# A change to a kernel

A Trainium2 kernel in raw Bass. Each change is traced through the code before it is run; then its result is given, and at the end why.

## The inputs

From the reference program:

~~~python
D_MODEL = 1024
BATCH = 1
SEQ = 256
DEPTH = 1
ATT_HEADS = 16
ATT_KV_HEADS = 2
ATT_HEAD_DIM = 64
WINDOW = 128
ROPE_DIM = ATT_HEAD_DIM // 4
ROPE_THETA = 500000.0
ML_HEADS = 8
ML_QK_DIM = 64
ML_V_DIM = 128
ML_CHUNK = 64
GATE_CAP = 15.0
PEER_HEADS = 8
PEER_KEY_DIM = 128
N_KEYS = 128
N_EXPERTS = N_KEYS * N_KEYS
PEER_TOPK = 16
PEER_TOKEN_BLOCK = 128
EPS = 1e-6
ATT_Q_W = ATT_HEADS * ATT_HEAD_DIM
ATT_KV_W = ATT_KV_HEADS * ATT_HEAD_DIM
ML_QK_W = ML_HEADS * ML_QK_DIM
ML_V_W = ML_HEADS * ML_V_DIM
IN_SPLITS = (ATT_Q_W, ATT_KV_W, ATT_KV_W, ML_QK_W, ML_QK_W, ML_V_W, ML_HEADS, ML_HEADS, ML_V_W, D_MODEL, D_MODEL)
IN_WIDTH = ATT_Q_W + 2 * ATT_KV_W + 2 * ML_QK_W + 2 * ML_V_W + 2 * ML_HEADS + 2 * D_MODEL
SB_HEADS = 8
SB_HEAD_DIM = 64
SB_WIDTH = SB_HEADS * SB_HEAD_DIM
Q_BLOCK = 128
HG_HEADS = 4
HG_KEY_DIM = 128
HG_VAL_DIM = 128
HG_KEY_WIDTH = HG_HEADS * HG_KEY_DIM
HG_WIDTH = HG_HEADS * HG_VAL_DIM
HG_CHUNK = 64
MIX_WIDTH = SB_WIDTH + HG_WIDTH
def setup_inputs(seed=0):
    out = dict(first_inputs(seed))
    for name, value in second_inputs(seed + 1).items():
        if name != "x":
            out[name + "_2"] = value
    return out
def setup_inputs(seed=0):
    import zlib
    import numpy as np
    out = dict(_drawn_inputs(seed))
    spreads = {}
    factors = {'ml_i_bias': 8.0,
     'q_norm_gain': 6.15,
     'k_norm_gain': 6.124,
     'attn_sinks': 28.399,
     'ml_out_norm_gain': 3.222,
     'norm1_g_2': 4.511,
     'q_norm_g_2': 25.824,
     'k_norm_g_2': 27.954,
     'lb_table_2': 3.214,
     'hg_norm_g_2': 8.0,
     'norm2_g_2': 13.508}
    for name, (base, spread) in spreads.items():
        noise = np.random.default_rng([zlib.crc32(name.encode()), seed]).standard_normal(out[name].shape)
        drawn = base * np.exp(spread * noise) if base else spread * noise
        out[name] = __import__('jax').numpy.asarray(drawn.astype(out[name].dtype))
    for name, factor in factors.items():
        out[name] = (out[name] * factor).astype(out[name].dtype)
    return out
~~~

## The kernel

This version passes the check below. Parts that the changes do not touch are left out, as marked.

~~~python
from contextlib import ExitStack
import numpy as np
import concourse.bass as bass
from concourse import mybir
F32 = mybir.dt.float32
R32 = mybir.dt.float32r
U32 = mybir.dt.uint32
I32 = mybir.dt.int32
ALU = mybir.AluOpType
ACT = mybir.ActivationFunctionType
AX = mybir.AxisListType.X
P = 128
S = 256
NB = S // P
D = 1024
KT = D // P
EPS = 1e-6
NEG = -1e30
AH, AKV, AD = 16, 2, 64
# ... lines 20 to 24 left out
PH, NKEY, TOPK = 8, 128, 16
# ... lines 26 to 43 left out
HGW = HH * HV
FF = -(-8 * D // (3 * 256)) * 256
W2N = 3 * SBW + 2 * HH * HK + 2 * HGW + 2 * D
CW = 512
# ... lines 48 to 53 stand in the diff
TWO_PI_PARTS = (6.28125, 0.0019352436065673828, 6.357301884918343e-08)
MAGIC = 12582912.0
# ... lines 56 to 58 left out
def build(nc, a, out):
    ctx = ExitStack()
    with ctx:
        def sb(name, shape, dt=F32):
            return ctx.enter_context(nc.sbuf_tensor(name, shape, dt))
        made = {}
        def sem(name):
            if name not in made:
                made[name] = ctx.enter_context(nc.semaphore(name))
            return made[name]
        NSMALL = 10
        with ExitStack() as shared:
            rows_w = shared.enter_context(nc.sbuf_tensor("rows_w", [P, 8, 2 * D], F32))
# ... lines 72 to 74 left out
        xres = sb("xres", [P, NB, D])
        with ExitStack() as shared:
            xn = shared.enter_context(nc.sbuf_tensor("xn", [P, NB, D], F32))
        hT_lo = sb("hT_lo", [P, KT, S], R32)
        hT_hi = sb("hT_hi", [P, KT, S], R32)
# ... lines 80 to 82 left out
        ps = ctx.enter_context(nc.psum_tensor("ps", [P, 8, 512], F32))
# ... lines 84 to 86 left out
            def take(self, *shape, dt=F32):
                n = int(np.prod(shape))
                v = (arena_r if dt == R32 else arena)[:, self.at:self.at + n]
                self.at += n
                assert self.at <= 23808, self.at
                if dt not in (F32, R32):
                    v = v.bitcast(dt)
                if len(shape) > 1:
                    names = "abcdef"[:len(shape)]
                    v = v.rearrange(f"p ({' '.join(names)}) -> p {' '.join(names)}",
                                    **{k: s for k, s in zip(names[1:], shape[1:])})
                return v
        ident = sb("ident", [P, P])
        ones = sb("ones", [P, P])
# ... lines 101 to 105 left out
        gcol = sb("gcol", [P, 4, KT])
# ... lines 107 to 109 left out
        ifbias = sb("ifbias", [P, 2, MH])
        pos_i = sb("pos_i", [P, NB], I32)
# ... lines 112 to 119 stand in the diff
        sgm = one.take(KT, S)
        mo = one.take(NB, MH * MV)
# ... lines 122 to 143 left out
        two = Area()
        h2 = two.take(NB, D)
# ... lines 146 to 155 left out
        bp = two.take(PR, TOPK, dt=U32)
        bij = two.take(2, PR * TOPK, dt=U32)
        bijf = two.take(2, PR * TOPK)
        exf = two.take(3, PR * TOPK)
# ... lines 160 to 165 stand in the diff
        wgt = sb("wgt", [P, 2, TOPK])
        diag = sb("diag", [P, 4, P])
        gsum = sb("gsum", [P, 2, PR])
        def at(first, *shape, dt=F32):
            return Area(first).take(*shape, dt=dt)
# ... lines 171 to 175 left out
        hv = at(11264, NB, HGW)
# ... lines 177 to 186 left out
        sg2 = [at(0, KT, S), at(8192, KT, S)]
        osbT_hi = at(3072, SBW // P, S, dt=R32)
        osbT_lo = at(16384, SBW // P, S, dt=R32)
        ohgT = at(20992, NB, HH, P)
        ohgT_hi = at(5120, HGW // P, S, dt=R32)
# ... lines 192 to 199 stand in the diff
        hidden = Area(3072 + 1024)
        hid_hi = hidden.take(4, 2, S, dt=R32)
        hid_lo = hidden.take(4, 2, S, dt=R32)
# ... lines 203 to 206 left out
        eps_col = sb("eps_col", [P, 1])
# ... lines 208 to 222 left out
        rows = sb("rows", [MH, 6, S])
        den = sb("den", [P, 4, NB, MH])
# ... lines 225 to 235 stand in the diff
        w1 = wview(a["w_in"])
        chunks = []
# ... lines 238 to 240 left out
        def add(name, view, done, n=2):
# ... lines 242 to 269 left out
        NPEER = len(chunks)
# ... lines 271 to 274 left out
        N2 = len(chunks)
# ... lines 276 to 278 left out
        NOUT = len(chunks)
# ... lines 280 to 282 left out
        NFFN = len(chunks)
        fg, fu = wview(a["w_ffn_gate_2"]), wview(a["w_ffn_up_2"])
        fd = wview(a["w_ffn_down_2"])
        NFF = FF // S
# ... lines 287 to 291 left out
        ffn_chunk = [n for n in range(NFFN, len(chunks)) if chunks[n][0] == "gate_up"]
        unit = {half: 2 * u for u, half in enumerate(halves)}
        ffn_halves = [half for half in halves if half[0] >= NFFN]
# ... lines 295 to 300 stand in the diff
            for g in range(len(views)):
                per_slot[n % SLOTS, g] = per_slot.get((n % SLOTS, g), 0) + 16
# ... lines 303 to 311 left out
        def upper_parts(act, n, g):
            act.wait_ge(slot_sem(n, g), loads[n, g])
            for u, t, cols in split_units(n, g):
                if u >= 4:
                    act.wait_ge(sem("unit_used"), u - 3)
                act.activation(w_hi[:, u // 2 % 2, t, 0:cols], raw_half(n, g)[:, t, 0:cols], ACT.Copy).then_inc(sem("hi_ready"), 1)
        def lower_parts(pool, n, g):
            for u, t, cols in split_units(n, g):
                pool.wait_ge(sem("hi_ready"), u + 1)
                pool.tensor_tensor(w_lo[:, u // 2 % 2, t, 0:cols], raw_half(n, g)[:, t, 0:cols], w_hi[:, u // 2 % 2, t, 0:cols].bitcast(F32),
                                   ALU.subtract).then_inc(sem("lo_ready"), 1)
# ... lines 323 to 332 left out
        def halves_of(first, last):
            return [(n, g) for n in range(first, last) for g in range(2)]
# ... lines 335 to 357 left out
        def _(sp):
            sp.dma_start(xres[:], a["x"].rearrange("(b p) n -> p b n", p=P)).then_inc(sem("x_loaded"), 16)
            sp.wait_ge(sem("x_loaded"), 16)
            sp.wait_ge(sem("small_loaded"), NSMALL * 16)
            for n, (nm, views) in enumerate(chunks):
                if n == NPEER:
                    sp.wait_ge(sem("x2_ready"), 4)
                    sp.dma_start(sk, a["sub_keys"]).then_inc(sem("sk_loaded"), 16)
                    sp.dma_start(n2row, a["n2row"]).then_inc(sem("sk_loaded"), 16)
                    sp.wait_ge(sem("row_free"), PICKS - TOPK + ARENA_ROWS + 4)
                for g, v in enumerate(views):
                    m = n - SLOTS
                    if m >= 0 and used[m] is not None:
                        if g == 0:
                            sp.wait_ge(sem(used[m][0]), used[m][1])
                    elif m >= 0:
                        for half in (range(g, g + 1) if used[n] is None else range(2)):
                            sp.wait_ge(sem("lo_ready"), unit[m, half] + 2)
                    if nm == "down":
                        to = raw_half(n, g).rearrange("p (r t) c -> p r (t c)", r=2)
                    elif nm in FLAT:
                        to = raw_half(n, g).rearrange("p t c -> p (t c)").rearrange("p (t c) -> p t c", c=CW)
                    elif used[n] is None:
                        to = raw_half(n, g)[:, :, 0:v.shape[2]]
# ... lines 382 to 390 stand in the diff
            def link(ins):
# ... lines 392 to 397 stand in the diff
            pool.memset(ones[:], 1.0)
            pool.memset(mask_band[:], 0.0)
# ... lines 400 to 410 left out
            for n, g in halves_of(0, NW1):
                lower_parts(pool, n, g)
            pool.iota(iota16[:], [[1, TOPK]], base=0, channel_multiplier=0, allow_small_or_imprecise_dtypes=True)
# ... lines 414 to 420 stand in the diff
            pool.affine_select(out=mask_str[:], in_=mask_str[:], compare_op=ALU.is_gt, fill=NEG, base=0,
                               pattern=[[1, P]], channel_multiplier=-1)
# ... lines 423 to 440 left out
            for g in range(NB * PH):
                if g % PR == 0:
                    pool.wait_ge(sem("routed"), g // PR + 1)
                for k in range(TOPK):
                    if g:
                        pool.wait_ge(sem("row_free"), (g - 1) * TOPK + k + 1)
                    elif k == ARENA_ROWS:
                        pool.wait_ge(sem("unit_used"), unit[NPEER - 1, 1] + 2)
                    j = g % PH * TOPK + k
                    pool.indirect_dma_start(pick_row(k, 0, 2 * D), None, a["peer_rows"],
                                            bass.IndirectOffsetOnAxis(ap=idx[:, g // PH, j:j + 1], axis=0)).then_inc(sem(f"row{k}"), 16)
# ... lines 452 to 463 stand in the diff
                act.activation(hT_hi[:, t, :], ps[:, t // 2, (t % 2) * S:(t % 2 + 1) * S], ACT.Copy,
# ... lines 465 to 474 stand in the diff
                dve.wait_ge(sem("sk_loaded"), 32)
                dve.wait_ge(sem("xn_ready"), 2 * NB)
                for b in range(NB):
                    ins = dve.tensor_tensor(h2[:, b, :], xn[:, b, :], n2row, ALU.mult)
                link(ins)
            dve.wait_ge(sem("turned"), KT // 2 * (k + 1))
            for t in range(KT):
                dve.wait_ge(sem("hT_hi_ready"), KT * k + t // 2 * 2 + 2)
                dve.scalar_tensor_tensor(out=hT_lo[:, t, :], in0=ps[:, t // 2, (t % 2) * S:(t % 2 + 1) * S], scalar=gcol[:, k, t:t + 1],
                                         in1=hT_hi[:, t, :].bitcast(F32), op0=ALU.mult, op1=ALU.subtract).then_inc(sem("hT_ready"), 1)
        def norm_pe(pe, k):
            for b in range(NB):
                pe.wait_ge(sem("xn_ready"), NB * k + b + 1)
                for t in range(KT):
                    ins = pe.transpose(ps[:, t // 2, (t % 2) * S + b * P:(t % 2) * S + (b + 1) * P],
                                       xn[:, b, t * P:(t + 1) * P], ident[:])
                    if b == NB - 1 and t % 2:
                        ins.then_inc(sem("turned"), 1)
        @block.tensor
        def _(pe):
            n_half = [0]
            def begin_half(evac, first):
                h = n_half[0]
                if h - first >= LB:
# ... lines 499 to 511 stand in the diff
                                to = bank[:, j * cols:(j + 1) * cols]
                                parts = ((x_hi[:, t, js], hi[:, t, 0:cols]), (x_hi[:, t, js], lo[:, t, 0:cols]), (x_lo[:, t, js], hi[:, t, 0:cols]))
                            else:
                                to = bank[:, j * S:(j + 1) * S]
                                parts = ((hi[:, t, js], x_hi[:, t, :]), (hi[:, t, js], x_lo[:, t, :]), (lo[:, t, js], x_hi[:, t, :]))
                            for e, (still, moving) in enumerate(parts):
                                ins = pe.matmul(to, still, moving, start=(t == 0 and j == 0 and e == 0), stop=(t == KT - 1 and e == 2),
                                                skip_group_check=True)
                    ins.then_inc(sem("unit_used"), 1)
            def half_whole(n, g, src, evac, done, first):
                if g == 0:
                    pe.wait_ge(slot_sem(n, 0), loads[n, 0])
                bank = begin_half(evac, first)
# ... lines 525 to 530 left out
            pe.wait_ge(sem("ident_ready"), 1)
            norm_pe(pe, 0)
            pe.wait_ge(sem("hT_ready"), KT)
# ... lines 534 to 591 left out
            def memory(h):
                if h >= 1:
# ... lines 594 to 597 left out
                    bank = ps[:, 6 + g % 2, :]
# ... lines 599 to 603 left out
                if h < MH:
# ... lines 605 to 609 left out
                    bank = ps[:, 4 + h % 2, :]
# ... lines 611 to 639 left out
            pe.wait_ge(sem("hT_ready"), 2 * KT)
# ... lines 641 to 652 left out
            for r, (n, g) in enumerate(halves_of(NQUERY, NPEER)):
                split_half(n, g, False, begin_half("q_evac", f))
                if r == 0:
                    pe.wait_ge(sem("sk_loaded"), 32)
# ... lines 657 to 662 stand in the diff
                for c in range(2):
                    ins = pe.matmul(acc[:, c, :], ident[:], xres[:, b, c * CW:(c + 1) * CW], start=True, stop=True)
                for p in range(b * PICKS // NB, (b + 1) * PICKS // NB):
                    pe.wait_ge(sem("diag_ready"), p + 1)
                    for c in range(2):
# ... lines 668 to 676 stand in the diff
                for j in range(8):
                    for b in range(NB):
                        ins = pe.transpose(ps[:, 4 + j // 2, (j % 2) * S + b * P:(j % 2) * S + (b + 1) * P],
                                           qk2[:, b, j * P:(j + 1) * P], ident[:])
# ... lines 681 to 715 left out
                    pe.wait_ge(sem("p2_evac"), 8)
# ... lines 717 to 733 left out
            def read(_):
                pe.wait_ge(sem("level_taken"), NLEV + 1)
                pe.wait_ge(sem("p2_evac"), 12)
# ... lines 737 to 745 left out
            def squares(_):
                pe.wait_ge(sem("osq_ready"), NB)
                for b in range(NB):
                    ins = pe.matmul(ps[:, 6 + b, :], ones[:], osq[:, b, :, :], start=True, stop=True)
                ins.then_inc(sem("osq_summed"), 1)
# ... lines 751 to 757 stand in the diff
            pe.wait_ge(sem("osb_split"), BATCHES)
            for v, (x_hi, x_lo) in enumerate(((osbT_hi, osbT_lo), (ohgT_hi, ohgT_lo))):
                if v:
                    pe.wait_ge(sem("ohg_ready"), 1)
                for g in range(2):
                    for u, _, _ in split_units(N2 + v, g):
                        pe.wait_ge(sem("lo_ready"), u + 1)
                        hi, lo = [w[:, u // 2 % 2].rearrange("p a c -> p (a c)").rearrange("p (t c) -> p t c", c=CW) for w in (w_hi, w_lo)]
                        for j in range(4):
                            to = ps[:, 4 * v + 2 * g + j // 2, (j % 2) * S:(j % 2 + 1) * S]
                            js = slice(j * P, (j + 1) * P)
                            for t in range(2 * (u % 2), 2 * (u % 2) + 2):
                                for e, (still, moving) in enumerate(((hi[:, t, js], x_hi[:, t, :]), (hi[:, t, js], x_lo[:, t, :]), (lo[:, t, js], x_hi[:, t, :]))):
                                    ins = pe.matmul(to, still, moving, start=(t == 0 and j % 2 == 0 and e == 0), stop=(t == KU - 1 and e == 2),
# ... lines 772 to 783 stand in the diff
                for u, _, _ in split_units(n, g):
                    j = u % 2
                    pe.wait_ge(sem("lo_ready"), u + 1)
                    hi, lo = [w[:, u // 2 % 2].rearrange("p (r t) c -> p r (t c)", r=2)[:, j, :] for w in (w_hi, w_lo)]
                    for b in range(NB):
                        for e in range(2):
                            h_hi, h_lo = hid_hi[:, c % 4, j, b * P:(b + 1) * P], hid_lo[:, c % 4, j, b * P:(b + 1) * P]
                            es = slice(e * CW, (e + 1) * CW)
# ... lines 792 to 803 stand in the diff
        @block.scalar
        def _(act):
            step = [0]
            def link(ins):
                step[0] += 1
                ins.then_inc(sem("act_step"), 1)
                act.wait_ge(sem("act_step"), step[0])
            for n, (t, v) in enumerate((("gcol", gcol[:]), ("mlgain", mlgain[:]), ("qkgain", qkgain[:]), ("sinks", sinks[:]),
# ... lines 812 to 817 stand in the diff
            def leave1(n, g):
                h = 2 * n + g
                nm = chunks[n][0]
                c = seen[:n].count(nm)
                act.wait_ge(sem("unit_used"), unit[n, g] + 2)
                bank = ps[:, h % LB, :]
# ... lines 824 to 910 left out
            for t in range(KT):
                act.wait_ge(sem("hm_turned"), t // 2 + 1)
                act.activation(hmT_hi[:, t, :], ps[:, 4 + t // 2, (t % 2) * S:(t % 2 + 1) * S], ACT.Copy,
                               scale=mlgain[:, t:t + 1]).then_inc(sem("hmT_hi_ready"), 1)
# ... lines 915 to 917 left out
            def leave_scores(r):
                act.wait_ge(sem("key_scores"), r + 1)
                h = r % NR * PR
                act.activation(scr[r // NR][:, h:h + PR, :, :].rearrange("p h q k -> p q h k"),
                               ps[:, 4 + 2 * (r % 2):6 + 2 * (r % 2), 0:PR * NKEY].rearrange("p q (h k) -> p q h k", h=PR),
                               ACT.Copy).then_inc(sem("scr_ready"), 1)
            for r, (n, g) in enumerate(halves_of(NQUERY, NPEER)):
                act.wait_ge(sem("unit_used"), unit[n, g] + 2)
                act.activation(qpT[:, PR * r:PR * (r + 1), :], ps[:, r % LB, :].rearrange("p (a b) -> p a b", a=PR),
                               ACT.Copy).then_inc(sem("q_evac"), 1)
# ... lines 928 to 932 left out
            def gate_exp(r):
                act.wait_ge(sem("best_shifted"), r + 1)
                x = gates[:, r * PR * TOPK:(r + 1) * PR * TOPK]
                act.activation(x, x, ACT.Exp).then_inc(sem("best_exp"), 1)
            def weights_of(g, k, n):
                o = g % 2
                act.wait_ge(sem("dot_done"), g * TOPK + k + n)
# ... lines 940 to 943 left out
                for i in range(k, k + n):
                    p = g * TOPK + i
# ... lines 946 to 955 stand in the diff
                    act.wait_ge(sem("gates_ready"), g // PR + 1)
                k = 0
                for n in gelu_steps(g):
# ... lines 959 to 971 stand in the diff
                h = 2 * c + g
                act.wait_ge(sem("unit_used"), unit[n, g] + 2)
                bank = ps[:, h % LB, :]
# ... lines 975 to 989 left out
                ins.then_inc(sem("p2_evac"), 1)
            def turn_sb(_):
                act.wait_ge(sem("sb_turned"), 1)
                for j in range(4):
                    ins = act.activation(qkT2[:, 2 * j:2 * j + 2, :], ps[:, 4 + j, :].rearrange("p (a b) -> p a b", a=2), ACT.Copy,
                                         scale=sbgain[:, j // 2:j // 2 + 1])
                ins.then_inc(sem("sbT_ready"), 1)
            def sb_root(_):
                act.wait_ge(sem("sb_ms"), 1)
                act.activation(hst2[:, 1, :, :], hst2[:, 0, :, :], ACT.Sqrt).then_inc(sem("sb_root"), 1)
# ... lines 1000 to 1006 stand in the diff
            def soft(k):
# ... lines 1008 to 1010 left out
                act.activation(e, e, ACT.Exp, scale=-1.0).then_inc(sem("soft_exp"), 1)
            def soft_ln(_):
                act.wait_ge(sem("soft_exp"), BATCHES)
                fz = "p k a b -> p (k a b)"
                act.activation(sp_.rearrange(fz), sp_.rearrange(fz), ACT.Ln, bias=1.0).then_inc(sem("sp_ln"), 1)
            def decay(k):
# ... lines 1017 to 1020 left out
                act.activation(x[:, :, 1, :], x[:, :, 1, :], ACT.Exp).then_inc(sem("diff_exp"), 1)
            def weights(k):
                act.wait_ge(sem("logw_ready"), k + 1)
                act.activation(zm[:, k, :, :], zm[:, k, :, :], ACT.Exp).then_inc(sem("w_ready"), 1)
            def osb(k):
                act.wait_ge(sem("osb_done"), k + 1)
                act.activation(osbT_hi[:, k, :], ps[:, 3, 0:S], ACT.Copy).then_inc(sem("osb_hi"), 1)
            def squares(_):
                act.wait_ge(sem("o_done"), 1)
                for b in range(NB):
                    act.activation(osq[:, b, :, :], ps[:, 4 + b, :].rearrange("p (a b) -> p a b", a=HH), ACT.Square).then_inc(sem("osq_ready"), 1)
            def hg_gate(_):
                act.wait_ge(sem("p2_evac"), 14)
# ... lines 1034 to 1040 stand in the diff
                act.activation(orr, orr, ACT.Exp, scale=-0.5).then_inc(sem("o_scaled"), 1)
            def gates2(_):
                act.wait_ge(sem("p2_evac"), len(halves2))
                for v in range(2):
                    act.activation(sg2[v], sg2[v], ACT.Sigmoid).then_inc(sem("g2_ready"), 1)
            def lb_exp(_):
                act.wait_ge(sem("lb_shifted"), 1)
                act.activation(lbs[:, 1:3, :], lbs[:, 1:3, :], ACT.Exp).then_inc(sem("lb_exp"), 1)
# ... lines 1049 to 1064 left out
            next2 = halves2 + halves_of(N2, N2 + 1)
            for i, (n, g) in enumerate(halves2):
                leave2(n, g)
# ... lines 1068 to 1086 stand in the diff
            def link(ins):
                step[0] += 1
                ins.then_inc(sem("dve_step"), 1)
                dve.wait_ge(sem("dve_step"), step[0])
# ... lines 1091 to 1106 left out
            NH = AH + AKV
            for b in range(NB):
                qk = p1[:, b, 0:NH * AD]
# ... lines 1110 to 1175 left out
            for j in range(4):
                bank = ps[:, 4 + j, :].rearrange("p (h b c) -> p h b c", h=2, b=2)
# ... lines 1178 to 1180 left out
            def mix(k):
# ... lines 1182 to 1184 left out
                    dve.wait_ge(sem("unit_used"), unit[NML, 0] + 2 * (k - 4) + 2)
                bank = ps[:, k % LB, :].rearrange("p (a b) -> p a b", a=2)
# ... lines 1187 to 1195 left out
            mixed = 0
# ... lines 1197 to 1231 left out
                dve.wait_ge(sem("unit_used"), unit[n, g] + 2)
# ... lines 1233 to 1312 left out
            for g in range(NB * PH):
# ... lines 1314 to 1316 left out
                for k in range(TOPK):
                    dve.wait_ge(sem(f"row{k}"), 16 * (g + 1))
                    row = pick_row(k, 0, D)
                    dve.tensor_tensor_reduce(row, row, h2[:, g // PH, :], 1.0, 0.0, ALU.mult, ALU.add,
# ... lines 1321 to 1327 stand in the diff
            dve.wait_ge(sem("lb_exp"), 1)
            link(dve.tensor_tensor(lbs[:, 3, :], lbs[:, 1, :], lbs[:, 2, :], ALU.add))
            link(dve.reciprocal(lbs[:, 4, :], lbs[:, 3, :]))
# ... lines 1331 to 1333 left out
            dve.wait_ge(sem("p2_evac"), 4)
# ... lines 1335 to 1338 left out
            dve.tensor_scalar(hst2[:, 0, :, :], hst2[:, 0, :, :], 1.0 / SD, EPS, ALU.mult, ALU.add).then_inc(sem("sb_ms"), 1)
# ... lines 1340 to 1346 left out
            dve.wait_ge(sem("p2_evac"), 6)
# ... lines 1348 to 1382 left out
            def take(k):
                dve.wait_ge(sem("level_done"), k + 1)
                if k == NLEV:
                    ins = dve.tensor_copy(ATx, ps[:, 6, :].rearrange("p (h t) -> p h t", h=HH))
                else:
                    m = ident[:] if k == 0 else lev_mask[:, k - 1, :]
                    for b in range(NB):
                        ins = dve.copy_predicated(AT[:, b, :, :], m.bitcast(U32).unsqueeze(1).broadcast_to([P, HH, P]),
                                                  ps[:, 6 + b, :].rearrange("p (h t) -> p h t", h=HH))
                ins.then_inc(sem("level_taken"), 1)
                dve.wait_ge(sem("level_taken"), k + 1)
# ... lines 1394 to 1403 left out
            dve.wait_ge(sem("p2_evac"), 8)
# ... lines 1405 to 1449 left out
            for v in range(2):
                dve.wait_ge(sem("g2_ready"), v + 1)
                for k in range(4):
                    if k % 2 == 0:
                        dve.wait_ge(sem("unit_used"), unit[N2 + v, k // 2] + 2)
# ... lines 1455 to 1484 stand in the diff
    col = lambda v: v.reshape(KT, P).T
    rep = lambda v: np.broadcast_to(v, (P,) + v.shape)
# ... lines 1487 to 1523 left out
~~~

## The check

Each version is built for the chip and then run in the instruction-level simulator with its race detector on. The run must end, and the outputs must be finite and agree with the reference within bounds. A version can fail by a data race, a semaphore race, a deadlock, NaN or inf, wrong values, a read of memory that it has not written, or a refusal by the build. The simulator fills memory that was never written with NaN and refuses most reads of bytes that still belong to an earlier tile. The race detector takes semaphore waits and drains, with what follows from them, as order. Queue order serves between TensorE's matmuls and transposes, except in the row-tile case below; on another engine it does not order a compute instruction's write after an earlier compute instruction's read, whatever the distance. It also counts as data races, when nothing orders them, two engines on one PSUM bank and 32-partition quadrant, reads included; two matmuls from different row tiles of one tiling mode into one bank and quadrant; and two Pool instructions in which different Q7 cores both read or both write the same 16 partitions, the cores being counted from each operand's start partition. A wait on an engine's compute instruction covers its earlier compute instructions. Most reads of SBUF or PSUM bytes last written under another tensor's name are refused, padding included.

## Change 1, to the kernel above

~~~diff
--- before.py
+++ after.py
@@ -48,6 +48,8 @@
 LB = 3
 PICKS = NB * PH * TOPK
 ARENA_ROWS = 7
+XN_ROW = 13
+LOG_EXP = "natural_log_exp_and_others"
 HALF = CW // 2
 SLOTS = 2
 KU = KT // 2
@@ -112,8 +114,8 @@
         freq = sb("freq", [P, RH])
         ss = sb("ss", [P, NB])
         ms = sb("ms", [P, NB])
-        sd = sb("sd", [P, NB])
         rr = sb("rr", [P, NB])
+        ssq = sb("ssq", [P, NB, 4])
         one = Area()
         p1 = one.take(NB, AH * AD + 2 * AKV * AD + 2 * MH)
         sga = one.take(KT, S)
@@ -160,6 +162,7 @@
         gates = two.take(NB * PH * TOPK)
         idx = two.take(NB, PH * TOPK, dt=U32)
         rows_a = two.take(ARENA_ROWS, 2 * D)
+        diag_r = two.take(NB, P)
         iota16 = sb("iota16", [P, TOPK])
         dots = sb("dots", [P, 2, TOPK])
         gelu = sb("gelu", [P, 2, TOPK])
@@ -192,8 +195,8 @@
         ohgT_lo = at(6144, HGW // P, S, dt=R32)
         osq = at(15360, NB, HH, P)
         orr = at(13312, NB, HH, P)
-        mixT2 = at(17408, KT, S)
-        tmp2 = at(22016, 2, S)
+        rbc = at(17408, S)
+        sqj = at(18432, NB, 4, S)
         mixT2_hi = at(10240, KT, S, dt=R32)
         mixT2_lo = at(12288, KT, S, dt=R32)
         silu = at(3072, 2, 2, S)
@@ -225,11 +228,11 @@
         def pick_row(k, first, n):
             if k < ARENA_ROWS:
                 return rows_a[:, k, first:first + n]
-            if k < ARENA_ROWS + 8:
-                return rows_w[:, k - ARENA_ROWS, first:first + n]
-            return xn[:].rearrange("p a b -> p (a b)")[:, first:first + n]
+            if k == XN_ROW:
+                return xn[:].rearrange("p a b -> p (a b)")[:, first:first + n]
+            return rows_w[:, RING_ROWS.index(k), first:first + n]
         def gelu_steps(g):
-            return (4, 4, 4, 4) if g < NB * PH - 1 else (4, 4, 4, 2, 1, 1)
+            return (4, 4, 4, 4) if g < NB * PH - 1 else (2, 2) + (1,) * 12
         block = ctx.enter_context(nc.Block())
         def wview(w):
             return w.rearrange("(t p) n -> p t n", p=P)
@@ -295,6 +298,8 @@
         down_half = [half for half in ffn_halves if chunks[half[0]][0] == "down"]
         ffn_unit = [unit[n, 0] for n in ffn_chunk]
         FLAT = ("down", "branch_sb", "branch_hg")
+        early = unit[NPEER, 0] // 2 % 2
+        RING_ROWS = (7, 8, 9, 10) + ((11, 14, 12, 15) if early == 0 else (14, 11, 15, 12))
         loads = {}
         per_slot = {}
         for n, (nm, views) in enumerate(chunks):
@@ -382,9 +387,12 @@
                     else:
                         to = ring[:, n % SLOTS, :, :]
                     sp.dma_start(to, v).then_inc(slot_sem(n, g), 16)
-            sp.wait_ge(sem("x5_ready"), 4)
-            sp.dma_start(out.rearrange("(b p) n -> p b n", p=P), xres[:]).then_inc(sem("stored"), 16)
-            sp.wait_ge(sem("stored"), 16)
+            for b in range(NB):
+                for e in range(2):
+                    es = slice(e * CW, (e + 1) * CW)
+                    sp.wait_ge(sem("x5_ready"), 2 * b + e + 1)
+                    sp.dma_start(out[b * P:(b + 1) * P, es], xres[:, b, es]).then_inc(sem("stored"), 16)
+            sp.wait_ge(sem("stored"), NB * 2 * 16)
         @block.gpsimd
         def _(pool):
             step = [0]
@@ -392,6 +400,7 @@
                 step[0] += 1
                 ins.then_inc(sem("pool_step"), 1)
                 pool.wait_ge(sem("pool_step"), step[0])
+            pool.memset(eps_col[:], EPS)
             link(pool.memset(ident[:], 0.0))
             pool.affine_select(out=ident[:], in_=ident[:], compare_op=ALU.not_equal, fill=1.0, base=0,
                                pattern=[[-1, P]], channel_multiplier=1).then_inc(sem("ident_ready"), 1)
@@ -414,7 +423,6 @@
             pool.memset(mask_str[:], 0.0)
             pool.memset(tri[:], 1.0)
             pool.memset(restart[:], 1.0)
-            pool.memset(eps_col[:], EPS)
             pool.wait_ge(sem("m_spread"), 1)
             pool.memset(restart64[:], 1.0)
             link(pool.memset(lev_mask[:], 0.0))
@@ -452,12 +460,15 @@
             for n, g in halves_of(NPEER, NFFN) + ffn_halves:
                 lower_parts(pool, n, g)
         def norm_act(act, k, ready, count, first):
-            if k != 2:
-                act.wait_ge(sem(ready), count)
-                for b in range(NB):
-                    act.activation(xn[:, b, :], xres[:, b, :], ACT.Square, accum_out=ss[:, b:b + 1]).then_inc(sem("sumsq"), 1)
-            act.wait_ge(sem("meansq"), k + 1)
-            act.activation(sd[:], ms[:], ACT.Sqrt).then_inc(sem("root"), 1)
+            act.preload_act_table_set(LOG_EXP)
+            act.wait_ge(sem(ready), count)
+            for b in range(NB):
+                ins = act.activation(xn[:, b, :], xres[:, b, :], ACT.Square, accum_out=ss[:, b:b + 1])
+            ins.then_inc(sem("sumsq"), 1)
+            act.wait_ge(sem("sumsq"), k + 1)
+            act.activation(ms[:], ss[:], ACT.Ln, scale=1.0 / D, bias=eps_col[:, 0:1]).then_inc(sem("log_ms"), 1)
+            act.wait_ge(sem("log_ms"), k + 1)
+            act.activation(rr[:], ms[:], ACT.Exp, scale=-0.5).then_inc(sem("root"), 1)
             upper_parts(act, first, 0)
             for t in range(KT):
                 act.wait_ge(sem("turned"), KT // 2 * k + t // 2 + 1)
@@ -465,10 +476,7 @@
                                scale=gcol[:, k, t:t + 1]).then_inc(sem("hT_hi_ready"), 1)
             upper_parts(act, first, 1)
         def norm_dve(dve, link, k):
-            dve.wait_ge(sem("sumsq"), NB * (k + 1))
-            dve.tensor_scalar(ms[:], ss[:], 1.0 / D, EPS, ALU.mult, ALU.add).then_inc(sem("meansq"), 1)
             dve.wait_ge(sem("root"), k + 1)
-            link(dve.reciprocal(rr[:], sd[:]))
             for b in range(NB):
                 dve.tensor_scalar(xn[:, b, :], xres[:, b, :], rr[:, b:b + 1], None, ALU.mult).then_inc(sem("xn_ready"), 1)
             if k == 1:
@@ -499,13 +507,15 @@
                     pe.wait_ge(sem(evac), h - first - LB + 1)
                 n_half[0] += 1
                 return ps[:, (h - first) % LB, :]
-            def split_half(n, g, tok, bank, x_hi=hT_hi, x_lo=hT_lo, mixed=None):
+            def split_half(n, g, tok, bank, x_hi=hT_hi, x_lo=hT_lo, mixed=None, fresh=None):
                 for u, ts, cols in split_units(n, g):
                     pe.wait_ge(sem("lo_ready"), u + 1)
                     if mixed:
                         pe.wait_ge(sem(mixed), ts.stop // 2)
                     hi, lo = w_hi[:, u // 2 % 2], w_lo[:, u // 2 % 2]
                     for t in range(ts.start, ts.stop):
+                        if fresh:
+                            pe.wait_ge(sem(fresh), max(t + 1, 2))
                         for j in range(2):
                             js = slice(j * P, (j + 1) * P)
                             if tok:
@@ -657,6 +667,13 @@
                 key_scores(r)
             for r in range(NR, NB * NR):
                 key_scores(r)
+            def turn_scaled(b):
+                pe.wait_ge(sem("r3_ready"), b + 1)
+                for t in range(KT):
+                    ins = pe.matmul(ps[:, t // 2, (t % 2) * S + b * P:(t % 2) * S + (b + 1) * P],
+                                    xres[:, b, t * P:(t + 1) * P], diag_r[:, b, :], start=True, stop=True)
+                    if t % 2:
+                        ins.then_inc(sem("x3_turned"), 1)
             for b in range(NB):
                 pe.wait_ge(sem("scr_ready"), NB * NR)
                 acc = ps[:, 6 - 2 * b:8 - 2 * b, :]
@@ -668,9 +685,9 @@
                         ins = pe.matmul(acc[:, c, :], diag[:, p % 4, :], pick_row(p % TOPK, D + c * CW, CW),
                                         start=False, stop=True, skip_group_check=True)
                     ins.then_inc(sem("row_free"), 1)
-            pe.wait_ge(sem("x3_ready"), NB)
-            norm_pe(pe, 2)
-            pe.wait_ge(sem("hT_ready"), 3 * KT)
+                    if p == PICKS // NB + 3 * TOPK:
+                        turn_scaled(0)
+            turn_scaled(1)
             def turn_sb(_):
                 pe.wait_ge(sem("sb_normed"), 1)
                 pe.wait_ge(sem("masks2_ready"), 1)
@@ -751,7 +768,7 @@
             f = n_half[0]
             do = {"turn_sb": turn_sb, "z": z_scores, "rest": rest, "osb": osb, "level": level, "read": read, "squares": squares}
             for i, (n, g) in enumerate(halves2):
-                split_half(n, g, chunks[n][0] in ("qk", "v", "hv"), begin_half("p2_evac", f))
+                split_half(n, g, chunks[n][0] in ("qk", "v", "hv"), begin_half("p2_evac", f), fresh=None if i else "h3_ready")
                 for what, k in after2[i]:
                     do[what](k)
             pe.wait_ge(sem("p2_evac"), len(halves2))
@@ -772,12 +789,17 @@
                                                     skip_group_check=True)
                         ins.then_inc(sem("unit_used"), 1)
             f = n_half[0]
-            for n, g in halves_of(NOUT, NFFN):
+            def turn_sum(i):
+                pe.wait_ge(sem("x4_ready"), i + 1)
+                for t in (2 * i, 2 * i + 1):
+                    for b in range(NB):
+                        ins = pe.transpose(ps[:, 4 + i, (t % 2) * S + b * P:(t % 2) * S + (b + 1) * P], xres[:, b, t * P:(t + 1) * P], ident[:])
+                ins.then_inc(sem("x4_turned"), 1)
+            for i, (n, g) in enumerate(halves_of(NOUT, NFFN)):
                 split_half(n, g, True, begin_half("x4_ready", f), mixT2_hi, mixT2_lo, "mix2_ready")
-            pe.wait_ge(sem("x4_ready"), 4)
-            norm_pe(pe, 3)
-            pe.wait_ge(sem("hT_ready"), 4 * KT)
-            f = n_half[0]
+                if i:
+                    turn_sum(i - 1)
+            turn_sum(3)
             def down(c):
                 n, g = down_half[c]
                 pe.wait_ge(sem("hid_ready"), c + 1)
@@ -792,12 +814,20 @@
                             for m, (still, moving) in enumerate(((h_hi, hi[:, es]), (h_hi, lo[:, es]), (h_lo, hi[:, es]))):
                                 ins = pe.matmul(ps[:, 4 + 2 * b + e, :], still, moving, start=(c == 0 and j == 0 and m == 0),
                                                 stop=(c == NFF - 1 and j == 1 and m == 2), skip_group_check=True)
-                    ins.then_inc(sem("unit_used"), 1)
+                            if c == NFF - 1 and j == 1:
+                                ins.then_inc(sem("down_done"), 1)
+                    pe.sem_inc(sem("unit_used"), 1)
             for c, n in enumerate(ffn_chunk):
                 if c >= 2:
                     pe.wait_ge(sem("hid_ready"), c - 1)
                 for g in range(2):
-                    split_half(n, g, False, ps[:, (2 * c + g) % 4, :])
+                    split_half(n, g, False, ps[:, (2 * c + g) % 4, :], fresh=None if c or g else "h4_ready")
+                    if c == 0 and g == 0:
+                        pe.wait_ge(sem("r4_ready"), 1)
+                        pe.wait_ge(sem("h4_ready"), 2)
+                        for b in range(NB):
+                            ins = pe.matmul(ps[:, 4, b * P:(b + 1) * P], ones[:], diag_r[:, b, :], start=True, stop=True)
+                        ins.then_inc(sem("rbc_done"), 1)
                 if c % 2 or c == NFF - 1:
                     for e in range(c - c % 2, c + 1):
                         down(e)
@@ -812,6 +842,7 @@
                          ("ifbias", ifbias[:]), ("pos", pos_i[:]), ("freq", freq[:]), ("sbgain", sbgain[:]), ("hgain", hgain[:]), ("lbt", lbt[:]))):
                 act.dma_start(v, a[t]).then_inc(sem("small_loaded"), 16)
             act.wait_ge(sem("small_loaded"), NSMALL * 16)
+            act.wait_ge(sem("ident_ready"), 1)
             norm_act(act, 0, "x_loaded", 16, 0)
             act.wait_ge(sem("masks_ready"), 1)
             seen = [chunks[n][0] for n in range(N2)]
@@ -946,10 +977,19 @@
                     if p >= 4:
                         act.wait_ge(sem("row_free"), p - 3)
                     act.activation(diag[:, p % 4, :], ident[:], ACT.Copy, scale=wgt[:, o, i:i + 1]).then_inc(sem("diag_ready"), 1)
-            def leave_peer(b):
-                act.wait_ge(sem("row_free"), (b + 1) * PICKS // NB)
-                act.activation(xres[:, b, :], ps[:, 6 - 2 * b:8 - 2 * b, :].rearrange("p a b -> p (a b)"), ACT.Copy).then_inc(sem("x3_ready"), 1)
-                act.wait_ge(sem("x3_ready"), b + 1)
+            def leave_first(_):
+                act.wait_ge(sem("row_free"), PICKS // NB)
+                act.activation(xres[:, 0, :], ps[:, 6:8, :].rearrange("p a b -> p (a b)"), ACT.Copy).then_inc(sem("x3_left"), 1)
+                act.wait_ge(sem("x3_left"), 1)
+                act.activation(h2[:, 0, :], xres[:, 0, :], ACT.Square, accum_out=ssq[:, 0, 0:1]).then_inc(sem("x3_sq"), 1)
+                act.wait_ge(sem("x3_sq"), 1)
+                link(act.activation(ms[:, 0:1], ssq[:, 0, 0:1], ACT.Ln, scale=1.0 / D, bias=eps_col[:, 0:1]))
+                act.activation(rr[:, 0:1], ms[:, 0:1], ACT.Exp, scale=-0.5).then_inc(sem("r3"), 1)
+            def upper_x3(b, t):
+                act.wait_ge(sem("x3_turned"), 4 * b + t // 2 + 1)
+                bs = slice(b * P, (b + 1) * P)
+                act.activation(hT_hi[:, t, bs], ps[:, t // 2, (t % 2) * S + b * P:(t % 2) * S + (b + 1) * P], ACT.Copy,
+                               scale=gcol[:, 2, t:t + 1]).then_inc(sem("h3_hi"), 1)
             gate_exp(0)
             for g in range(NB * PH):
                 if g % PR == 0:
@@ -959,13 +999,25 @@
                     weights_of(g, k, n)
                     k += n
                     if g == PH and k == n:
-                        leave_peer(0)
+                        leave_first(0)
+                    if g == PH + 4 and k == n:
+                        for t in range(KT):
+                            upper_x3(0, t)
                 if g % PR == 0 and g // PR + 1 < NB * NR:
                     gate_exp(g // PR + 1)
-            act.activation(h2[:, 0, :], xres[:, 0, :], ACT.Square, accum_out=ss[:, 0:1]).then_inc(sem("sumsq"), 1)
-            leave_peer(1)
-            act.activation(h2[:, 1, :], xres[:, 1, :], ACT.Square, accum_out=ss[:, 1:2]).then_inc(sem("sumsq"), 1)
-            norm_act(act, 2, "x3_ready", NB, NPEER)
+            act.preload_act_table_set(LOG_EXP)
+            act.wait_ge(sem("row_free"), PICKS - TOPK + XN_ROW)
+            upper_parts(act, NPEER, 0)
+            act.wait_ge(sem("row_free"), PICKS)
+            act.activation(xres[:, 1, 0:CW], ps[:, 4, :], ACT.Copy).then_inc(sem("x3_left"), 1)
+            act.activation(h2[:, 1, 0:CW], ps[:, 4, :], ACT.Square, accum_out=ssq[:, 1, 0:1]).then_inc(sem("x3_sq"), 1)
+            act.wait_ge(sem("x3_sq"), 2)
+            act.wait_ge(sem("x3_sum"), 1)
+            link(act.activation(ms[:, 0:1], ssq[:, 1, 0:1], ACT.Ln, scale=1.0 / D, bias=ms[:, 1:2]))
+            act.activation(rr[:, 1:2], ms[:, 0:1], ACT.Exp, scale=-0.5).then_inc(sem("r3"), 1)
+            for t in range(KT):
+                upper_x3(1, t)
+            upper_parts(act, NPEER, 1)
             def leave2(n, g):
                 nm = chunks[n][0]
                 c = n - NPEER
@@ -1000,7 +1052,7 @@
             def log_f(_):
                 act.wait_ge(sem("lb_ready"), 1)
                 act.wait_ge(sem("key_ready"), 1)
-                act.preload_act_table_set("natural_log_exp_and_others")
+                act.preload_act_table_set(LOG_EXP)
                 for h in range(HH):
                     ins = act.activation(hf[:, h, :], hf[:, h, :], ACT.Ln, scale=lbs[:, 3, h:h + 1], bias=lbs[:, 0, h:h + 1])
                 ins.then_inc(sem("logf_ready"), 1)
@@ -1034,7 +1086,7 @@
                 act.activation(hg, hg, ACT.Silu).then_inc(sem("hg_ready"), 1)
             def o_scale(_):
                 act.wait_ge(sem("osq_summed"), 1)
-                act.preload_act_table_set("natural_log_exp_and_others")
+                act.preload_act_table_set(LOG_EXP)
                 for b in range(NB):
                     ins = act.activation(orr[:, b, :, :], ps[:, 6 + b, :].rearrange("p (a b) -> p a b", a=HH), ACT.Ln, scale=1.0 / HV, bias=eps_col[:, 0:1])
                 link(ins)
@@ -1068,19 +1120,58 @@
                 upper_parts(act, *next2[i + 2])
                 for part, k in act2[i]:
                     part(k)
-            for n, g in halves_of(N2 + 1, NFFN):
-                upper_parts(act, n, g)
-            norm_act(act, 3, "x4_ready", 4, NFFN)
+            def upper_mix(k):
+                act.wait_ge(sem("mix2_sum"), k + 1)
+                act.activation(mixT2_hi[:, 2 * k:2 * k + 2, :], ps[:, 4 + k, :].rearrange("p (a b) -> p a b", a=2), ACT.Copy).then_inc(sem("mix2_hi"), 1)
+            def upper_x4(i):
+                act.wait_ge(sem("x4_turned"), i + 1)
+                for t in (2 * i, 2 * i + 1):
+                    act.activation(hT_hi[:, t, :], ps[:, 4 + i, (t % 2) * S:(t % 2 + 1) * S], ACT.Copy, scale=gcol[:, 3, t:t + 1]).then_inc(sem("h4_hi"), 1)
+            def squares_x4(i):
+                act.wait_ge(sem("x4_ready"), i + 1)
+                for b in range(NB):
+                    act.activation(sqj[:, b, i, :], xres[:, b, i * HALF:(i + 1) * HALF], ACT.Square, accum_out=ssq[:, b, i:i + 1]).then_inc(sem("x4_sq"), 1)
+            upper_parts(act, N2 + 1, 0)
+            upper_parts(act, N2 + 1, 1)
+            upper_parts(act, NOUT, 0)
+            upper_mix(0)
+            upper_mix(1)
+            upper_parts(act, NOUT, 1)
+            upper_mix(2)
+            upper_mix(3)
+            act.preload_act_table_set(LOG_EXP)
+            upper_parts(act, NOUT + 1, 0)
+            upper_parts(act, NOUT + 1, 1)
+            upper_x4(0)
+            squares_x4(0)
+            upper_parts(act, NFFN, 0)
+            upper_x4(1)
+            squares_x4(1)
+            upper_x4(2)
+            upper_x4(3)
+            upper_parts(act, NFFN, 1)
+            squares_x4(2)
+            squares_x4(3)
+            act.wait_ge(sem("x4_sum"), 1)
+            link(act.activation(ms[:], ms[:], ACT.Ln, scale=1.0 / D, bias=eps_col[:, 0:1]))
+            act.activation(rr[:], ms[:], ACT.Exp, scale=-0.5).then_inc(sem("r4"), 1)
+            act.wait_ge(sem("rbc_done"), 1)
+            act.activation(rbc, ps[:, 4, 0:S], ACT.Copy).then_inc(sem("rbc_ready"), 1)
+            def hidden_hi(c):
+                act.wait_ge(sem("hid_sum"), c + 1)
+                if c >= 4:
+                    act.wait_ge(sem("unit_used"), unit[down_half[c - 4]] + 2)
+                act.activation(hid_hi[:, c % 4, :, :], ps[:, (2 * c + 1) % 4, :].rearrange("p (a b) -> p a b", a=2), ACT.Copy).then_inc(sem("hid_hi"), 1)
             c = 0
             for i, (n, g) in enumerate(ffn_halves):
-                if chunks[n][0] == "gate_up" and g == 0:
-                    act.wait_ge(sem("unit_used"), ffn_unit[c] + 2)
-                    if c >= 2:
-                        act.wait_ge(sem("hid_ready"), c - 1)
-                    act.activation(silu[:, c % 2, :, :], ps[:, (2 * c) % 4, :].rearrange("p (a b) -> p a b", a=2), ACT.Silu).then_inc(sem("silu_ready"), 1)
-                    c += 1
                 for half in ffn_halves[i + 2:i + 3]:
                     upper_parts(act, *half)
+                if chunks[n][0] == "gate_up" and g == 0:
+                    act.wait_ge(sem("gate_scaled"), c + 1)
+                    act.activation(silu[:, c % 2, :, :], silu[:, c % 2, :, :], ACT.Silu).then_inc(sem("silu_ready"), 1)
+                elif chunks[n][0] == "gate_up":
+                    hidden_hi(c)
+                    c += 1
         @block.vector
         def _(dve):
             step = [0]
@@ -1321,7 +1412,25 @@
                                              dots[:, o, k:k + 1]).then_inc(sem("dot_done"), 1)
                     if k % 4 == 3 and o == 0 and r + 1 < NB * NR:
                         route_part(r + 1, k // 4)
-            norm_dve(dve, link, 2)
+                if g == PH + 1:
+                    dve.wait_ge(sem("r3"), 1)
+                    dve.tensor_scalar(diag_r[:, 0, :], ident[:], rr[:, 0:1], None, ALU.mult).then_inc(sem("r3_ready"), 1)
+            def lower_x3(b, t):
+                dve.wait_ge(sem("h3_hi"), KT * b + t // 2 * 2 + 2)
+                bs = slice(b * P, (b + 1) * P)
+                return dve.scalar_tensor_tensor(out=hT_lo[:, t, bs], in0=ps[:, t // 2, (t % 2) * S + b * P:(t % 2) * S + (b + 1) * P],
+                                                scalar=gcol[:, 2, t:t + 1], in1=hT_hi[:, t, bs].bitcast(F32), op0=ALU.mult, op1=ALU.subtract)
+            dve.wait_ge(sem("row_free"), PICKS - TOPK + XN_ROW + 1)
+            for t in range(KT):
+                lower_x3(0, t)
+            dve.wait_ge(sem("row_free"), PICKS)
+            link(dve.tensor_copy(xres[:, 1, CW:D], ps[:, 5, :]))
+            link(dve.tensor_tensor_reduce(h2[:, 1, CW:D], xres[:, 1, CW:D], xres[:, 1, CW:D], 1.0, 0.0, ALU.mult, ALU.add, ssq[:, 1, 1:2]))
+            dve.tensor_scalar(ms[:, 1:2], ssq[:, 1, 1:2], 1.0 / D, EPS, ALU.mult, ALU.add).then_inc(sem("x3_sum"), 1)
+            dve.wait_ge(sem("r3"), 2)
+            dve.tensor_scalar(diag_r[:, 1, :], ident[:], rr[:, 1:2], None, ALU.mult).then_inc(sem("r3_ready"), 1)
+            for t in range(KT):
+                lower_x3(1, t).then_inc(sem("h3_ready"), 1)
             link(dve.tensor_tensor(lbs[:, 0, :], lbt[:, 0, :], lbt[:, 1, :], ALU.max))
             dve.tensor_tensor(lbs[:, 1:3, :], lbt[:], lbs[:, 0:1, :].broadcast_to([P, 2, HH]), ALU.subtract).then_inc(sem("lb_shifted"), 1)
             dve.memset(AT, 0.0)
@@ -1455,30 +1564,51 @@
                     t = slice(2 * k, 2 * k + 2)
                     bank = ps[:, 4 * v + k, :].rearrange("p (a b) -> p a b", a=2)
                     if v == 0:
-                        link(dve.tensor_tensor(mixT2[:, t, :], bank, sg2[0][:, t, :], ALU.mult))
+                        link(dve.tensor_tensor(bank, bank, sg2[0][:, t, :], ALU.mult))
                     else:
-                        link(dve.tensor_tensor(tmp2, bank, sg2[1][:, t, :], ALU.mult))
-                        link(dve.tensor_tensor(mixT2[:, t, :], mixT2[:, t, :], tmp2, ALU.add))
-                        link(dve.tensor_copy(mixT2_hi[:, t, :], mixT2[:, t, :]))
-                        dve.tensor_tensor(mixT2_lo[:, t, :], mixT2[:, t, :], mixT2_hi[:, t, :].bitcast(F32), ALU.subtract).then_inc(sem("mix2_ready"), 1)
-                        dve.wait_ge(sem("mix2_ready"), k + 1)
+                        link(dve.tensor_tensor(sg2[1][:, t, :], bank, sg2[1][:, t, :], ALU.mult))
+                        dve.tensor_tensor(bank, ps[:, k, :].rearrange("p (a b) -> p a b", a=2), sg2[1][:, t, :], ALU.add).then_inc(sem("mix2_sum"), 1)
+                        if k % 2:
+                            for i in (k - 1, k):
+                                dve.wait_ge(sem("mix2_hi"), i + 1)
+                                ti_ = slice(2 * i, 2 * i + 2)
+                                dve.tensor_tensor(mixT2_lo[:, ti_, :], ps[:, 4 + i, :].rearrange("p (a b) -> p a b", a=2),
+                                                  mixT2_hi[:, ti_, :].bitcast(F32), ALU.subtract).then_inc(sem("mix2_ready"), 1)
+            def lower_x4(i):
+                for t in (2 * i, 2 * i + 1):
+                    dve.wait_ge(sem("h4_hi"), 2 * i + 2)
+                    dve.scalar_tensor_tensor(out=hT_lo[:, t, :], in0=ps[:, 4 + i, (t % 2) * S:(t % 2 + 1) * S], scalar=gcol[:, 3, t:t + 1],
+                                             in1=hT_hi[:, t, :].bitcast(F32), op0=ALU.mult, op1=ALU.subtract).then_inc(sem("h4_ready"), 1)
             for i, (n, g) in enumerate(halves_of(NOUT, NFFN)):
                 add_half(i, n, g, "x4_ready")
-            norm_dve(dve, link, 3)
+                if 1 <= i <= 2:
+                    lower_x4(i - 1)
+            lower_x4(2)
+            lower_x4(3)
+            dve.wait_ge(sem("x4_sq"), 4 * NB)
+            dve.tensor_reduce(ms[:], ssq[:], AX, ALU.add).then_inc(sem("x4_sum"), 1)
+            dve.wait_ge(sem("r4"), 1)
+            for b in range(NB):
+                ins = dve.tensor_scalar(diag_r[:, b, :], ident[:], rr[:, b:b + 1], None, ALU.mult)
+            ins.then_inc(sem("r4_ready"), 1)
+            dve.wait_ge(sem("rbc_ready"), 1)
             for c in range(NFF):
+                dve.wait_ge(sem("unit_used"), ffn_unit[c] + 2)
+                x = silu[:, c % 2, :, :]
+                up = ps[:, (2 * c + 1) % 4, :].rearrange("p (a b) -> p a b", a=2)
+                dve.tensor_tensor(x, ps[:, (2 * c) % 4, :].rearrange("p (a b) -> p a b", a=2), rbc.unsqueeze(1).broadcast_to([P, 2, S]),
+                                  ALU.mult).then_inc(sem("gate_scaled"), 1)
                 dve.wait_ge(sem("unit_used"), ffn_unit[c] + 4)
                 dve.wait_ge(sem("silu_ready"), c + 1)
-                if c >= 4:
-                    dve.wait_ge(sem("unit_used"), unit[down_half[c - 4]] + 2)
-                x = silu[:, c % 2, :, :]
-                link(dve.tensor_tensor(x, x, ps[:, (2 * c + 1) % 4, :].rearrange("p (a b) -> p a b", a=2), ALU.mult))
-                link(dve.tensor_copy(hid_hi[:, c % 4, :, :], x))
-                dve.tensor_tensor(hid_lo[:, c % 4, :, :], x, hid_hi[:, c % 4, :, :].bitcast(F32), ALU.subtract).then_inc(sem("hid_ready"), 1)
-            dve.wait_ge(sem("unit_used"), unit[down_half[NFF - 1]] + 2)
+                dve.tensor_tensor(up, x, up, ALU.mult).then_inc(sem("hid_sum"), 1)
+                dve.wait_ge(sem("hid_hi"), c + 1)
+                dve.tensor_tensor(hid_lo[:, c % 4, :, :], up, hid_hi[:, c % 4, :, :].bitcast(F32), ALU.subtract).then_inc(sem("hid_ready"), 1)
             for b in range(NB):
-                for c in range(2):
-                    dve.tensor_tensor(xres[:, b, c * CW:(c + 1) * CW], xres[:, b, c * CW:(c + 1) * CW],
-                                      ps[:, 4 + 2 * b + c, :], ALU.add).then_inc(sem("x5_ready"), 1)
+                for e in range(2):
+                    es = slice(e * CW, (e + 1) * CW)
+                    dve.wait_ge(sem("down_done"), 2 * b + e + 1)
+                    dve.scalar_tensor_tensor(out=xres[:, b, es], in0=ps[:, 4 + 2 * b + e, :], scalar=rr[:, b:b + 1], in1=xres[:, b, es],
+                                             op0=ALU.mult, op1=ALU.add).then_inc(sem("x5_ready"), 1)
 def lay_out(inp):
     c = np.ascontiguousarray
     f = lambda k: np.asarray(inp[k])
~~~

### Trace

1. Hunks in order.
 - Constants XN_ROW, LOG_EXP. `sd` goes, `ssq` [P,2,4] comes. `diag_r` is taken in the arena.
 - `mixT2`/`tmp2` go; `rbc` at 17408 and `sqj` at 18432 come.
 - `pick_row` is remapped by RING_ROWS; the last `gelu_steps` is finer.
 - SP stores in four pieces. Pool's `eps_col` memset moves first.
 - `norm_act`/`norm_dve` use Ln/Exp.
 - `split_half` gains `fresh`; `turn_scaled` replaces `norm_pe(pe, 2)`.
 - `turn_sum` replaces `norm_pe(pe, 3)`; `down` gets `down_done` and `pe.sem_inc`; the rbc matmul writes bank 4.
 - ScalarE: `leave_first`, `upper_x3`, `upper_mix`, `upper_x4`, `squares_x4`, `hidden_hi`.
 - VectorE: `lower_x3`, in-place PSUM mixing, `lower_x4`, scaled gate, final scale by `rr`.

2. Row remap. `rows_w` has 8 rows of 2048 floats. A ring of 2·8·512 floats takes rows 0-3, and w_hi/w_lo buffers of 2048 floats fit one row each (their allocation is left out). With early = 0, picks 11, 14, 12, 15 land on w_hi[0], w_hi[1], w_lo[0], w_lo[1]. `upper_parts(act, NPEER, 0)` follows row_free ≥ PICKS−16+13, so picks 0..12 are consumed, including 11 and 12. The second half follows row_free PICKS, so 14 and 15 are consumed. Pool's lower part waits hi_ready, hence inherits this. SP's wait of PICKS−16+11 covers picks 7..10. Early = 1 swaps consistently. Closed.

3. Early norm. Does `eps_col` exist when read as bias? Pool writes it before the select that increments ident_ready, and ScalarE waits on that. sumsq, log_ms and root each rise once per k, and waits are k+1. The Ln/Exp pair gives 1/sqrt(ss/D+EPS) in fp32. Closed.

4. First token block of x3. At g=8, after its first weights, ScalarE waits row_free 128; all diags to p=127 were issued at g=7, so PE can arrive. It copies banks 6:8 to xres[0], squares into h2[0] (no more readers: dot_done passed 128), and increments r3 to 1. VectorE meets r3 after the g=9 dots and increments r3_ready. PE turns after p=176, which is g=11. ScalarE's `upper_x3(0, t)` comes at g=12, after the diag for p=176, so no cycle forms. Turned data goes to banks 0-3 while accumulation runs in 4 and 5; start=True in another bank cannot clear those bits.

5. Second block. ScalarE reads bank 4, VectorE bank 5, so no collision. The sum is ssq[1,0]/D plus ms[1]=ssq[1,1]/D+EPS; x3_sum orders it. `turn_scaled(1)` waits r3_ready 2, queued behind `lower_x3(0, ·)`; does an outstanding read of banks 0-3 remain? VectorE's wait for r3 2 and the diag_r write follow it, and the wait on that write covers its earlier reads. x3_turned thresholds run 5..8, matching four increments per block. VectorE waits h3_hi 10 before bank 0 of block 1, so ScalarE has left it.

6. `fresh`. The first phase-two half writes bank 0 while `lower_x3(1, ·)` reads banks 0-3. `max(t + 1, 2)` asks h3_ready 2 at t=0: both reads of bank 0 are over. At t=7 it asks 8, so later halves in banks 1 and 2 are safe. Closed.

7. Mixing. `tensor_tensor(bank, bank, sg2...)` has one PSUM input, fp32 out; the v=1 sum likewise has one. ScalarE reads bank 4+k after mix2_sum k+1; VectorE returns to it after mix2_hi. PE's first output half writes bank 0 after mix2_ready 2, when k=0 has been read; its second unit asks 4, freeing banks 1 and 2. ScalarE issues both `upper_mix` pairs before the parts that depend on their use. Closed.

8. x4. Half i covers columns 256i..256i+255, which are t=2i, 2i+1. `turn_sum(0)` follows half 1, `turn_sum(3)` follows all. VectorE order is add0, add1, lower0, add2, lower1, add3, lower2, lower3; ScalarE's upper_x4(0) needs only turn_sum(0), so each wait has an earlier supplier. Half 3 needs x4_ready 1. The squares yield 8 increments, matching 4·NB. FFN's bank 0 is safe since PE passed x4_ready 4 in `turn_sum(3)`.

9. rbc. ones.T @ diag(r) gives r per token column on every partition. Bank 4 was read by lower_x4(0), and PE waits h4_ready 2. ScalarE copies after rbc_done; down's first write to bank 4 needs hid_ready 1, which follows rbc_ready. Gate is scaled before Silu, up's factor arrives through `rr[:, b:b + 1]` at the end: correct algebra. diag_r adds 256 floats to an arena whose other takes are partly left out; the sum cannot be formed.

10. FFN loop. c=0: upper(half 2) needs half 0 used; gate_scaled 1 needs rbc_ready, already queued. Half 3, then hid_sum 1. c=2 reuses banks 0 and 1 after hid_ready 1, which follows both readers. silu reuse after two trips is ordered by hid_hi, since ScalarE waited hid_sum. down_done rises in order b0e0, b0e1, b1e0, b1e1, matching 2b+e+1; each sits on the bank's last matmul.

11. `pe.sem_inc(sem("unit_used"), 1)`. Does it signal completion? The Trainium skill's PSUM page warns that an increment on a trailing sequencer instruction may fire at dispatch, while a matmul is in flight. The waits it serves guard w_hi and hid_hi overwrites by `upper_parts` and `hidden_hi`; it also mixes with matmul-attached increments of the same semaphore. On silicon semantics this is a hazard for B or C. The stated check, however, orders by a wait on an engine's instruction covering that engine's earlier ones; if this increment counts as a PE instruction, the matmuls before it are covered and the count rises in order. How the builder lowers `sem_inc` is not printed, so the step stays open.

12. Stores wait x5_ready 2b+e+1, and 64 on `stored` equals four DMAs. Unit coverage elsewhere is unchanged.

13. Forecast: every printed bank handoff, count and buffer reuse closes, and no cycle is found. The riskiest new access is the w_hi/hid_hi overwrite behind `sem_inc`, closed only by "a wait on an engine's compute instruction covers its earlier compute instructions". A pass is slightly likelier than a race there.

Verdict before the run: it passes the check (chance of passing: 56 in 100).

### Result

The version failed with a semaphore race.

~~~text
SemaphoreRace: PE (I-6871) increments semaphore 127:unit_used from 144 to 145 and is not ordered after DVE (I-12026)'s wait for it >= 142, which can be met by PE (I-6806) (incremented it to 142) and also by this update: on hardware the wait may pass after either.
~~~

## Trying a fix

Step 11 names the line. I-6871 is the `pe.sem_inc` after `down`'s first unit, raising `unit_used` to 145. Sequencer-only, it is unordered behind matmul I-6806, which reached 142 for DVE's gate wait. The count can ride on matmuls again; the final unit's count has no printed waiter.

~~~diff
--- before.py
+++ after.py
@@ -817,5 +817,6 @@
                             if c == NFF - 1 and j == 1:
                                 ins.then_inc(sem("down_done"), 1)
-                    pe.sem_inc(sem("unit_used"), 1)
+                    if c < NFF - 1 or j == 0:
+                        ins.then_inc(sem("unit_used"), 1)
             for c, n in enumerate(ffn_chunk):
                 if c >= 2:
~~~

Every `unit_used` increment now completes with a matmul, so 145 follows 142 in PE order. The last matmul of the final unit keeps only `down_done`, avoiding two increments on one instruction. The total falls by one, yet `upper_parts` asks at most for its unit number minus 3, and `hidden_hi` stops four chunks earlier. A left-out wait or a second fault hidden behind this race, perhaps in arena reuse, is the remaining risk; a pass is likelier. Chance of passing: 75 in 100.

The patched version passed the check.

The run confirms that putting the count back on the matmul ends the race and that no second fault shows in the check; the patched version was not run on a chip. It cures the fault and adds no order beyond the matmul's own. It gives up only the last unit's count, for which no printed line waits; `down_done` and the rest of the change stay. No other printed `sem_inc` needs mending.

## Why change 1 failed

An increment not counted by a wait must be ordered after that wait or after the counted increments. `down(0)` waits `hid_ready` 1, which precedes DVE's c = 1 wait, so the first fails. The Trainium skill's PSUM page says that semaphore ops wait only for dispatch, so the second fails too. Before, `ins.then_inc` supplied it by matmul order. A chip could be harmed too: weight buffers could be overwritten under matmuls in flight.

The trace in hindsight. Step 11 found the line and the right page, then failed to conclude. It left open whether the increment "counts as a PE instruction", and step 13 let "a wait on an engine's compute instruction covers its earlier compute instructions" carry the pass. That rule was assumed to reach a bare semaphore op, although the same PSUM page names semaphore ops as sequencer-only and asks for the increment on the producing matmul.

Step 11 noted the mix with matmul-attached increments, but weighed only overwrites of `w_hi` and `hid_hi`. Step 13 then claimed that every printed count closes, which was false for `unit_used`, and did not list the lower waits that an early count could satisfy. `dve.wait_ge(sem("unit_used"), ffn_unit[c] + 2)` stands in the changed VectorE loop. Set beside the matmul-attached increments of `split_half`, it showed a semaphore race rather than an open question about lowering.

To carry over. When a change moves an increment from an engine instruction to a separate semaphore instruction, treat it as able to fire once the earlier instructions are dispatched. A wait that counts it then no longer shows that the earlier work is complete, unless the engine has waited for that work or drained before it. For each lower wait on that semaphore, check that the increment is ordered after the wait or after the increments that the wait counts.
